# A change to a kernel

A Trainium2 kernel in raw Bass. Each change is traced through the code before it is run; then its result is given, and at the end why.

## The inputs

From the reference program:

~~~python
D_MODEL = 1024
BATCH = 1
SEQ = 256
DEPTH = 2
DEC_BATCH = 8
DEC_SEQ = 8
PAST_LEN = 2048
PAGE_SIZE = 128
D_MIX = 2 * D_MODEL
HG_WIDTH = D_MIX // 2
HG_KDIM = 128
HG_HEADS = HG_WIDTH // HG_KDIM
HG_VDIM = HG_WIDTH // HG_HEADS
HG_CHUNK = 32
LB_FLOOR = 1e-30
M_DINNER = D_MIX - HG_WIDTH
M_HEADDIM = 64
M_HEADS = M_DINNER // M_HEADDIM
M_DSTATE = 128
M_GROUPS = 2
CONV_W = 4
CONV_DIM = M_DINNER + 2 * M_GROUPS * M_DSTATE
M_CHUNK = 64
DT_MIN = 0.001
DT_MAX = 0.1
D_FF = 2816
EPS = 1e-6
PROJ_SIZES = (HG_HEADS * HG_KDIM, HG_HEADS * HG_KDIM, HG_HEADS * HG_VDIM, HG_HEADS * HG_VDIM, M_DINNER, CONV_DIM, M_HEADS)
D_PROJ = sum(PROJ_SIZES)
PROJ_SPLITS = tuple(int(s) for s in np.cumsum(PROJ_SIZES)[:-1])
kernel_name = "hymba_hgrn2_mamba2_macaron_step"
_drawn_inputs = setup_inputs
def setup_inputs(seed: int = 0) -> dict:
    key = jax.random.key(seed)
    ks = jax.random.split(key, 24)
    f32 = jnp.float32
    def nrm(k, shape, fan):
        return jax.random.normal(k, shape, f32) * (fan ** -0.5)
    def gauss(k, shape, s=1.0):
        return jax.random.normal(k, shape, f32) * s
    dt = jnp.exp(jax.random.uniform(ks[9], (DEPTH, M_HEADS), f32) * (math.log(DT_MAX) - math.log(DT_MIN)) + math.log(DT_MIN))
    return {
        "x_prompt": gauss(ks[0], (BATCH, SEQ, D_MODEL)),
        "x_sample": gauss(ks[1], (DEC_BATCH, DEC_SEQ, D_MODEL)),
        "state_hgrn": gauss(ks[2], (DEPTH, DEC_BATCH, HG_HEADS, HG_KDIM, HG_VDIM), 0.5),
        "state_ssm": gauss(ks[3], (DEPTH, DEC_BATCH, M_HEADS, M_HEADDIM, M_DSTATE), 0.5),
        "state_conv": gauss(ks[4], (DEPTH, DEC_BATCH, CONV_W - 1, CONV_DIM)),
        "w_in": nrm(ks[5], (DEPTH, D_MODEL, D_PROJ), D_MODEL),
        "hg_lb_logits": gauss(ks[6], (DEPTH, HG_HEADS * HG_KDIM)),
        "conv_w": nrm(ks[7], (DEPTH, CONV_W, CONV_DIM), CONV_W),
        "conv_b": gauss(ks[8], (DEPTH, CONV_DIM), 0.02),
        "dt_bias": dt + jnp.log(-jnp.expm1(-dt)),
        "a_log": jnp.log(jax.random.uniform(ks[10], (DEPTH, M_HEADS), f32, minval=1.0, maxval=16.0)),
        "d_skip": 1.0 + gauss(ks[11], (DEPTH, M_HEADS), 0.1),
        "hg_norm_w": 1.0 + gauss(ks[12], (DEPTH, HG_WIDTH), 0.05),
        "ssm_norm_w": 1.0 + gauss(ks[13], (DEPTH, M_DINNER), 0.05),
        "w_out": nrm(ks[14], (DEPTH, D_MIX, D_MODEL), D_MIX),
        "ffn1_w_gate": nrm(ks[15], (DEPTH, D_MODEL, D_FF), D_MODEL),
        "ffn1_w_up": nrm(ks[16], (DEPTH, D_MODEL, D_FF), D_MODEL),
        "ffn1_w_down": nrm(ks[17], (DEPTH, D_FF, D_MODEL), D_FF),
        "ffn2_w_gate": nrm(ks[18], (DEPTH, D_MODEL, D_FF), D_MODEL),
        "ffn2_w_up": nrm(ks[19], (DEPTH, D_MODEL, D_FF), D_MODEL),
        "ffn2_w_down": nrm(ks[20], (DEPTH, D_FF, D_MODEL), D_FF),
        "norm_gain": 1.0 + gauss(ks[21], (DEPTH, 6, D_MODEL), 0.05),
    }
def setup_inputs(seed=0):
    import zlib
    import numpy as np
    out = dict(_drawn_inputs(seed))
    spreads = {}
    factors = {}
    for name, (base, spread) in spreads.items():
        noise = np.random.default_rng([zlib.crc32(name.encode()), seed]).standard_normal(out[name].shape)
        drawn = base * np.exp(spread * noise) if base else spread * noise
        out[name] = __import__('jax').numpy.asarray(drawn.astype(out[name].dtype))
    for name, factor in factors.items():
        out[name] = (out[name] * factor).astype(out[name].dtype)
    return out
~~~

## The kernel

This version passes the check below. Parts that the changes do not touch are left out, as marked.

~~~python
from contextlib import ExitStack
import concourse.bass as bass
from concourse import mybir
F32 = mybir.dt.float32
F32R = mybir.dt.float32r
I32 = mybir.dt.int32
U8 = mybir.dt.uint8
ACT = mybir.ActivationFunctionType
ALU = mybir.AluOpType
ds = bass.ds
P = 128
LAYERS = 2
D = 1024
DT_ = D // P
# ... lines 15 to 17 left out
T = SEQ + NS
FF = 2816
FT = FF // P
KD = 128
HH_ = 8
HG = 4
MH, HD = 16, 64
PAIRS = MH // 2
CT = 12
# ... lines 27 to 29 left out
XBW = PADP + NB * PADS
# ... lines 31 to 39 left out
U_IN = U_DOWN1 + FT // 2
U_OUT = U_IN + 26
U_UP2 = U_OUT + 8
U_DOWN2 = U_UP2 + FT
UNITS = U_DOWN2 + FT // 2
# ... lines 45 to 49 left out
C_GAIN, C_HGN, C_SSN, C_CB, C_CW, C_LBF, C_OML, C_DSK, C_DTB, C_A, C_END = (
# ... lines 51 to 53 left out
TILES = ((0, 128), (128, 128), (256, 64))
TURNS = (0, 2, 1)
SPARE = ((0, 0, 192), (1, 192, 128))
ENTRY, END = (7, 0, 1, 2, 3, 4, 5, 6), tuple(range(DT_))
SPLIT_AT = (0, 8, 12)
# ... lines 59 to 61 left out
    def __init__(self, ctx, nc, name, per_layer, before=0):
        self.sem = ctx.enter_context(nc.semaphore(name))
        self.per_layer, self.before = per_layer, before
    def after(self, l, n):
        return l * self.per_layer + (n + self.before)
# ... lines 67 to 69 left out
def build(nc, a, o, ctx):
# ... lines 71 to 80 left out
    X, at = place("X", [P, DT_, T], F32, at)
    at_xh = at
    XH, at = place("XH", [P, DT_, T], F32R, at)
    at_xl = at
    XL, at = place("XL", [P, DT_, T], F32R, at)
    at_hh = at
    HH, at = place("HH", [P, FT, T], F32R, at)
    at_hl = at
    HL, at = place("HL", [P, FT, T], F32R, at)
# ... lines 90 to 93 left out
    ONES, at = place("ONES", [P, P], F32, at)
# ... lines 95 to 104 left out
    EPST, at = place("EPST", [P, 1], F32, at)
# ... lines 106 to 109 left out
    DTR, _ = place("DTR", [P, T], F32, at_cumt)
    RINV, at = place("RINV", [P, T], F32, at)
    WDT, at = place("WDT", [P, DT_, 32], F32, at)
    DSEL, at = place("DSEL", [P, MH], F32, at)
# ... lines 114 to 119 left out
    XROW, e = place("XROW", [P, 3, D], F32, arena)
# ... lines 121 to 132 left out
    MS, e = place("MS", [P, DT_, T], F32, arena)
    SQ, e = place("SQ", [P, DT_, T], F32, e)
# ... lines 135 to 139 left out
    YROW, _ = place("YROW", [P, 3, D], F32, at_sg)
# ... lines 141 to 144 left out
    PRE1, _ = place("PRE1", [P, HG, T], F32, at_hh + 8 * T * 4)
    KF1, _ = place("KF1", [P, HG, T], F32, at_hh + 12 * T * 4)
    QF1, _ = place("QF1", [P, HG, T], F32, at_hl + 8 * T * 4)
    VF1, _ = place("VF1", [P, HG, T], F32, at_hl + 12 * T * 4)
    GO1, _ = place("GO1", [P, HG, T], F32, at_hl + 4 * T * 4)
# ... lines 150 to 152 left out
    SQO, _ = place("SQO", [P, HG, T], F32, at_w)
    FS, _ = place("FS", [P, HG, T], F32, at_w)
    RTO, _ = place("RTO", [P, T], F32, at_w + HG * T * 4)
    QM, _ = place("QM", [P, 2, HG, P], F32, e)
    VF0, e = place("VF0", [P, HG, T], F32, e)
    PROJ = ((PRE0, KF0, QF0, VF0, GO0), (PRE1, KF1, QF1, VF1, GO1))
# ... lines 159 to 175 left out
    ACC0, _ = place("ACC0", [P, 4, XBW], F32, at_acc)
# ... lines 177 to 183 left out
    Z, _ = place("Z", [P, PAIRS, T], F32, at_hl + 8 * T * 4)
# ... lines 185 to 191 left out
    CS, _ = place("CS", [P, CT, 27], F32, at_ktok)
# ... lines 193 to 205 left out
    ST, _ = place("ST", [P, 2, 2, 2, P], F32, ebt)
# ... lines 207 to 215 left out
    SQS, _ = place("SQS", [P, PAIRS, T], F32, at_xb)
    PS = ctx.enter_context(nc.psum_tensor("PS", [P, 8, 512], F32))
# ... lines 218 to 235 left out
    lo_ready = sig("lo_ready", UNITS, 2)
    unit_done = sig("unit_done", UNITS, 2)
    par_ready = sig("par_ready", 1)
    presq_ready = sig("presq_ready", 24)
    bank_done = sig("bank_done", 3 * (DT_ - 1))
    postsq_ready = sig("postsq_ready", 3 * DT_)
    sqsum_ready = sig("sqsum_ready", 3 * (DT_ - 2))
# ... lines 243 to 248 left out
    xl_ready = sig("xl_ready", 20)
# ... lines 250 to 276 left out
    hs_in = tuple(sig(f"hs_in{s}", 2 * 16 * n) for s, n in enumerate(SLOT_HEADS))
    hs_stored = tuple(sig(f"hs_stored{s}", 2 * 16 * n, 16) for s, n in enumerate(SLOT_HEADS))
# ... lines 279 to 297 left out
    dsel_ready = sig("dsel_ready")
    ah_ready = sig("ah_ready", 8)
    al_ready = sig("al_ready", 8)
    fs_ready = sig("fs_ready", 2)
    dtp_ready = sig("dtp_ready", 1)
    dtr_ready = sig("dtr_ready", 1)
    dturn_ready = sig("dturn_ready", 1)
# ... lines 305 to 335 left out
    ms_in = tuple(sig(f"ms_in{s}", 16 * n) for s, n in enumerate((3, 3, 2)))
    ms_stored = tuple(sig(f"ms_stored{s}", 16 * n, 16) for s, n in enumerate((3, 3, 2)))
# ... lines 338 to 354 left out
    sstat_ready = sig("sstat_ready", 1)
    sroot_ready = sig("sroot_ready", 2)
# ... lines 357 to 364 left out
    def unit(u0, i=None, step=2):
        if i is None:
            return u0 % 2, u0, u0 // 2
        return u0 % 2, i * step + u0, i * (step // 2) + u0 // 2
    @block.sync
    def _(sp):
        sp.dma_start(XROW[:, 0:2, :], a["x_prompt"][0].rearrange("(n p) d -> p n d", p=P)).then_inc(x_rows_in.sem, 16)
        sp.dma_start(XROW[0:NS, 2, :], a["x_sample"].rearrange("b t d -> (b t) d")).then_inc(x_rows_in.sem, 16)
        def fetch_columns(l, w, u, c0):
            slot, n, _ = u
            sp.wait_ge(lo_ready.sem, lo_ready.after(l, n) + (1 - 2))
            src = w[ds(l, 1), :, ds(c0, 256)].rearrange("o (k p) c -> p (o k) c", p=P)
            sp.dma_start(RAW[:, slot, :].rearrange("p (k c) -> p k c", c=256), src).then_inc(raw_landed[slot].sem, 16)
        def fetch_rows(l, w, u, r0):
            slot, n, _ = u
            sp.wait_ge(lo_ready.sem, lo_ready.after(l, n) + (1 - 2))
            src = w[ds(l, 1), ds(r0, 256), :].rearrange("o (k p) c -> p (o k) c", p=P)
            sp.dma_start(RAW[:, slot, :].rearrange("p (k c) -> p k c", c=D), src).then_inc(raw_landed[slot].sem, 16)
# ... lines 383 to 402 left out
        for l in range(LAYERS):
            ffn(l, U_UP1, U_DOWN1, "ffn1_w_gate", "ffn1_w_up", "ffn1_w_down")
            for g in range(2):
                for c, c0 in enumerate((COL_F, COL_Q, COL_V, COL_GO)):
                    for s in range(2):
                        fetch_columns(l, a["w_in"], unit(U_IN + 2 * c + s, g, 8), g * 512 + (c0 + 256 * s))
            for first, n, c0 in ((U_IN + 16, 3, COL_X), (U_IN + 22, 2, COL_Z)):
# ... lines 410 to 416 left out
            for i in range(3):
                fetch_rows(l, a["w_out"], unit(U_OUT + i), i * 256)
            sp.wait_ge(xc_ready.sem, xc_ready.after(l, 2))
            ssm_state_in(l, 2)
            for i in range(PAIRS):
# ... lines 422 to 424 left out
                if i == 4:
                    fetch_rows(l, a["w_out"], unit(U_OUT + 3), 3 * 256)
            for i in range(2):
                fetch_rows(l, a["w_out"], unit(U_OUT + 4, i), i * 512 + 1024)
                fetch_rows(l, a["w_out"], unit(U_OUT + 5, i), i * 512 + 1280)
# ... lines 430 to 437 left out
    def _(pool):
# ... lines 439 to 443 left out
        nc.gpsimd.tensor_tensor(DSEL[:], IDENT[:, 0:MH], IDENT[:, 32:32 + MH], ALU.add).then_inc(dsel_ready.sem, 1)
        for j in (2, 3):
            pool.wait_ge(dsel_ready.sem, j - 1)
            nc.gpsimd.tensor_tensor(DSEL[:], DSEL[:], IDENT[:, 32 * j:32 * j + MH], ALU.add).then_inc(dsel_ready.sem, 1)
# ... lines 448 to 459 left out
        def hgrn(l, g):
            if g == 0:
                pool.wait_ge(unit_done.sem, unit_done.after(l, U_IN + 1))
# ... lines 463 to 465 left out
            one = ONES[:, 0:1].rearrange("p (a b) -> p a b", a=1).broadcast_to([P, HG, T])
# ... lines 467 to 491 left out
        def mamba(l):
            pool.wait_ge(xb_ready.sem, xb_ready.after(l, 12))
            pool.wait_ge(upd_ready.sem, upd_ready.after(l, 8))
            nc.gpsimd.tensor_tensor(CS[:, :, 0:3], XB[:, :, SEQ:PADP],
                                    ONES[:, 0:1].rearrange("p (a b) -> p a b", a=1).broadcast_to([P, CT, 3]),
# ... lines 497 to 510 left out
            for j, n in enumerate(TURNS):
                tn = TILES[n][1]
# ... lines 513 to 553 left out
    def _(act):
        def copy(out, in_, scale=1.0):
            return nc.scalar.activation(out, in_, ACT.Copy, scale=scale)
        def split_hi(l, u):
            slot, n, k = u
            act.wait_ge(raw_landed[slot].sem, raw_landed[slot].after(l, k * 16 + 16))
            act.wait_ge(unit_done.sem, unit_done.after(l, n) + (1 - 2))
            copy(WH[:, slot, :], RAW[:, slot, :]).then_inc(hi_ready.sem, 1)
        def ahead(u):
            return u[0], u[1] + 2, u[2] + 1
        with nc.allow_non_contiguous_dma("small parameter rows"):
# ... lines 565 to 573 left out
            for n, name in enumerate(("dt_bias", "a_log", "d_skip")):
                act.dma_start(PROWC[:, n, :, :], a[name].rearrange("(o l) h -> o l h", o=1)).then_inc(params_in.sem, 16)
        act.wait_ge(const_step.sem, 2)
        for s in (s2_stored, *hs_stored, *ms_stored, *sp_stored):
            copy(FREE[:], EPST[:]).then_inc(s.sem, 16)
            act.wait_ge(s.sem, 16)
        for n in (0, 2):
            t0, tn = TILES[n]
            act.wait_ge(x_turned.sem, n + 1)
            copy(X[:, :, t0:t0 + tn],
# ... lines 584 to 588 left out
        split_hi(0, unit(0))
        def x_of(l, i, n):
            act.wait_ge(x_ready.sem, x_ready.after(l, 8 * i + n - 7) if i or l else x_ready.before)
        def inverse_root(l, n, to, ps):
            act.wait_ge(stat_ready.sem, stat_ready.after(l, n))
            nc.scalar.activation(to, ps, ACT.Ln, bias=EPST[:], scale=1.0 / D).then_inc(root_ready.sem, 1)
            act.wait_ge(root_ready.sem, root_ready.after(l, n))
            nc.scalar.activation(RINV[:], RINV[:], ACT.Exp, scale=-0.5).then_inc(rinv_ready.sem, 1)
        def pre_norm(l, i):
            to, ready = (HH, ah_ready) if i == 1 else (XH, xh_ready)
            for n, k in enumerate(ENTRY):
                x_of(l, i, n)
                copy(to[:, k], X[:, k], gain(l, 2 * i, k)).then_inc(ready.sem, 1)
                nc.scalar.activation(SQ[:, k], X[:, k], ACT.Square).then_inc(presq_ready.sem, 1)
                if n == 3:
# ... lines 604 to 612 stand in the diff
            nc.scalar.preload_act_table_set("natural_log_exp_and_others")
            for m in range(DT_):
                if m < DT_ - 1:
                    act.wait_ge(bank_done.sem, bank_done.after(l, 7 * i + m + 1))
                else:
                    act.wait_ge(unit_done.sem, unit_done.after(l, last_unit + 1))
                nc.scalar.activation(SQ[:, m], PS[:, m, 0:T], ACT.Square).then_inc(postsq_ready.sem, 1)
            inverse_root(l, 2 * i + 2, RINV[:].rearrange("p (b t) -> p b t", b=2), PS[:, 0:2, T:T + HALF_T])
        def ffn(l, f, up, down):
            def pair(j, par, gate, up_):
                act.wait_ge(unit_done.sem, unit_done.after(l, gate[1]) + 1)
                split_hi(l, ahead(gate))
                act.wait_ge(gr_ready.sem, gr_ready.after(l, j) + 1)
                nc.scalar.activation(SG[:, par], SG[:, par], ACT.Silu).then_inc(sg_ready.sem, 1)
                split_hi(l, ahead(up_))
                act.wait_ge(h_ready.sem, h_ready.after(l, j) + 1)
                copy(HH[:, ds(j * 2 - 22 * f, 2), :], HF[:, par]).then_inc(hh_ready.sem, 1)
# ... lines 630 to 632 left out
            act.wait_ge(unit_done.sem, unit_done.after(l, up + 20) + 1)
            split_hi(l, unit(up + 22))
            act.wait_ge(gr_ready.sem, gr_ready.after(l, 11 * f + 11))
            nc.scalar.activation(SG[:, 0], SG[:, 0], ACT.Silu).then_inc(sg_ready.sem, 1)
            split_hi(l, unit(up + 23))
            act.wait_ge(h_ready.sem, h_ready.after(l, 11 * f + 11))
            copy(HH[:, 20:22, :], HF[:, 0]).then_inc(hh_ready.sem, 1)
            with act.Fori(0, 4) as i:
                split_hi(l, unit(down + 2, i))
                split_hi(l, unit(down + 3, i))
            split_hi(l, unit(down + 10))
            if f == 0:
                split_hi(l, unit(down + 11))
            elif l + 1 < LAYERS:
                split_hi(l + 1, unit(0))
# ... lines 648 to 652 left out
                          ).then_inc(hs_in[s].sem, 16)
        def projected(l, g, c):
            u = unit(U_IN + 8 * g + c)
            act.wait_ge(unit_done.sem, unit_done.after(l, u[1]) + 1)
            if g == 0 and c:
                split_hi(l, ahead(u))
            b = 6 if g else 2 * (c % 4)
            ps = PS[:, b:b + 2, 0:T]
            h = slice(2 * (c % 2), 2 * (c % 2) + 2)
            pre, kf, qf, vf, go = PROJ[g]
            if c < 2:
                if g == 0:
# ... lines 665 to 670 stand in the diff
            elif c < 4:
                if g == 0 and c == 2:
                    return
                copy(qf[:, h], ps, QSCALE).then_inc(q_ready.sem, 1)
            elif c < 6:
                copy(vf[:, h], ps).then_inc(v_ready.sem, 1)
            else:
                nc.scalar.activation(go[:, h], ps, ACT.Silu).then_inc(go_ready.sem, 1)
            if g:
                split_hi(l, ahead(u))
        def conv_input(l, j):
            u = unit(U_IN + 16 + j)
            act.wait_ge(unit_done.sem, unit_done.after(l, u[1]) + 1)
# ... lines 684 to 688 left out
            split_hi(l, ahead(u))
        def values(l, g):
            for j, n in enumerate(TURNS):
                tn = TILES[n][1]
                act.wait_ge(vturn_ready.sem, vturn_ready.after(l, g * 3 + j + 1))
                copy(VTOK[0:tn, n, :], PS[0:tn, 4 + j % 2, :]).then_inc(vtok_ready.sem, 1)
        def newest_tap(l, q):
# ... lines 696 to 699 left out
            for c in range(4):
                k = 4 * q + c
                nc.scalar.activation(ACC[q][:, c, 0:CVW], XB[:, k, CW - 1:XBW], ACT.Identity, bias=col(C_CB + k),
                                     scale=col(C_CW + 3 * CT + k)).then_inc(acc_ready.sem, 1)
# ... lines 704 to 709 left out
        def gate(l, j):
            u = unit(U_IN + 22 + j)
            act.wait_ge(unit_done.sem, unit_done.after(l, u[1]) + 1)
            b = 4 if j == 1 else 6
            nc.scalar.activation(Z[:, 2 * j:2 * j + 2, :], PS[:, b:b + 2, 0:T], ACT.Silu).then_inc(z_ready.sem, 1)
            split_hi(l, ahead(u))
        def hgrn(l, g):
# ... lines 717 to 733 left out
            for j, n in enumerate(TURNS):
                tn = TILES[n][1]
# ... lines 736 to 758 left out
            nc.scalar.activation(RTO[:], PS[:, 4, 0:T], ACT.Ln, bias=EPST[:], scale=1.0 / KD).then_inc(oroot_ready.sem, 1)
            act.wait_ge(oroot_ready.sem, oroot_ready.after(l, g + 1))
            nc.scalar.activation(RTO[:], RTO[:], ACT.Exp, scale=-0.5).then_inc(orinv_ready.sem, 1)
# ... lines 762 to 769 left out
            copy(HH[:, 4 * g:4 * g + 4, :], SQO[:]).then_inc(ohh_ready.sem, 1)
# ... lines 771 to 773 left out
        def softplus(l):
            nc.scalar.preload_act_table_set("natural_log_exp_and_others")
            for f in range(2):
                for r, n in ROWS:
# ... lines 778 to 780 left out
                    else:
                        act.wait_ge(dt_exp.sem, dt_exp.after(l, 2))
                        nc.scalar.activation(DTW[r, 3, n], DTW[r, 2, n], ACT.Ln, bias=1.0).then_inc(dt_exp.sem, 1)
        def mamba(l):
# ... lines 785 to 788 left out
            for k, (r, n) in enumerate(ROWS):
# ... lines 790 to 818 left out
            def tokens(j):
                n = TURNS[j]
                tn = TILES[n][1]
# ... lines 822 to 826 left out
            last_gate = unit(U_IN + 25)
            act.wait_ge(unit_done.sem, unit_done.after(l, last_gate[1]) + 1)
# ... lines 829 to 835 left out
            for i in range(PAIRS):
# ... lines 837 to 841 left out
                if i:
                    act.wait_ge(y_ready.sem, y_ready.after(l, i))
                for s in range(2):
                    for h in range(2):
                        c = P * s + HD * h
                        copy(YX[:, s, h], PS[:, 1, c:c + HD], ECX[:, s, 2 * i + h:2 * i + h + 1]).then_inc(yx_ready.sem, 1)
                act.wait_ge(sp_stored[i % 2].sem, sp_stored[i % 2].after(l, i // 2 * 16))
                copy(SP[:, i % 2], PS[:, 1, 2 * P:3 * P]).then_inc(spn_ready.sem, 1)
                if i + 1 < PAIRS:
                    decays(i + 1)
                if i == 1:
                    split_hi(l, ahead(last_gate))
            nc.scalar.preload_act_table_set("natural_log_exp_and_others")
# ... lines 855 to 877 stand in the diff
                          ).then_inc(wdt_in.sem, 16)
            pre_norm(l, 0)
            ffn(l, 0, U_UP1, U_DOWN1)
            post_norm(l, 0, U_DOWN1 + 10)
            act.dma_start(CROW[:], a["state_conv"][ds(l, 1)].rearrange("o b j (q c) -> (o b j q) c", q=4)).then_inc(crow_in.sem, 16)
            pre_norm(l, 1)
            for c in range(8):
                projected(l, 0, c)
                if c == 2:
                    softplus(l)
            for g in range(2):
                hgrn(l, g)
            mamba(l)
            post_norm(l, 1, U_OUT + 7)
# ... lines 892 to 900 left out
    def _(dve):
        V = nc.vector
        def split_lo(l, u):
            slot, n, _ = u
            dve.wait_ge(hi_ready.sem, hi_ready.after(l, n) + 1)
            V.tensor_tensor(WL[:, slot, :], RAW[:, slot, :], WH[:, slot, :].bitcast(F32), ALU.subtract).then_inc(lo_ready.sem, 1)
        def ahead(u):
            return u[0], u[1] + 2, u[2] + 1
        for s in (lo_ready, h_ready):
# ... lines 910 to 915 left out
        V.memset(ONES[:], 1.0).then_inc(const_step.sem, 1)
        V.memset(EPST[:], EPS).then_inc(const_step.sem, 1)
# ... lines 918 to 947 left out
        t0, tn = TILES[1]
        dve.wait_ge(x_turned.sem, 2)
        V.tensor_copy(X[:, :, t0:t0 + tn],
# ... lines 951 to 980 left out
        dve.wait_ge(lb_step.sem, 10)
        V.tensor_scalar(PALL[:, :, C_LBF:C_LBF + 8], LBW[:, 0:2], LB_FLOOR, None, ALU.max).then_inc(lb_step.sem, 1)
        V.tensor_scalar(PALL[:, :, C_OML:C_OML + 8], LBW[:, 0:2], -1.0, 1.0, ALU.mult, ALU.add).then_inc(lb_step.sem, 1)
        V.tensor_scalar(PALL[:, :, C_A:C_A + MH], PALL[:, :, C_A:C_A + MH], -1.0, None, ALU.mult).then_inc(lb_step.sem, 1)
        dve.wait_ge(lb_step.sem, 13)
        dve.wait_ge(params_done.sem, 8)
        def pre_norm(l):
            dve.wait_ge(rinv_ready.sem, rinv_ready.after(l, 3))
            def low(c):
                dve.wait_ge(xh_ready.sem, xh_ready.after(l, SPLIT_AT[1] + c + 1))
                V.tensor_tensor(XL[:, 2 * c:2 * c + 2], XN[:, 2 * c:2 * c + 2], XH[:, 2 * c:2 * c + 2].bitcast(F32),
                                ALU.subtract).then_inc(xl_ready.sem, 1)
# ... lines 993 to 1000 stand in the diff
        def low_gained(l, i, n):
            k = ENTRY[n]
            if i == 1:
                dve.wait_ge(ah_ready.sem, ah_ready.after(l, n + 1))
            else:
                dve.wait_ge(xh_ready.sem, xh_ready.after(l, SPLIT_AT[i] + n + 1))
            hi, lo = (HH, HL) if i == 1 else (XH, XL)
            V.scalar_tensor_tensor(lo[:, k], X[:, k], gain(l, 2 * i, k), hi[:, k].bitcast(F32), ALU.mult, ALU.subtract
                                   ).then_inc((al_ready if i == 1 else xl_ready).sem, 1)
        def post_norm(l, i, last_unit):
            for m in range(1, DT_ - 1):
                dve.wait_ge(postsq_ready.sem, postsq_ready.after(l, 8 * i + m + 1))
# ... lines 1013 to 1019 left out
            def scale(n):
# ... lines 1021 to 1026 left out
            scale(0)
            for n in range(DT_):
                if n + 1 < DT_:
                    scale(n + 1)
# ... lines 1031 to 1033 left out
            low(DT_ - 1)
            if i < 2:
                split_lo(l, unit(last_unit + 2))
            elif l + 1 < LAYERS:
                split_lo(l + 1, unit(1))
        def ffn(l, f, up, down):
            def pair(j, par, hl, gate, up_):
                dve.wait_ge(rinv_ready.sem, rinv_ready.after(l, 4 * f + 1))
                dve.wait_ge(unit_done.sem, unit_done.after(l, gate[1]) + 1)
# ... lines 1043 to 1045 left out
                split_lo(l, ahead(gate))
                dve.wait_ge(sr_ready.sem, sr_ready.after(l, j) + 1)
                dve.wait_ge(unit_done.sem, unit_done.after(l, up_[1]) + 1)
                V.tensor_tensor(HF[:, par], SR[:, par], PS[:, 4 * par + 2:4 * par + 4, 0:T], ALU.mult).then_inc(h_ready.sem, 1)
                split_lo(l, ahead(up_))
                dve.wait_ge(hh_ready.sem, hh_ready.after(l, j) + 1)
                V.tensor_tensor(HL[:, hl, :], HF[:, par], HH[:, hl, :].bitcast(F32), ALU.subtract).then_inc(hl_ready.sem, 1)
# ... lines 1053 to 1056 left out
            with dve.Fori(0, 4) as i:
                split_lo(l, unit(down + 2, i))
                split_lo(l, unit(down + 3, i))
            split_lo(l, unit(down + 10))
            if f == 0:
                split_lo(l, unit(down + 11))
            elif l + 1 < LAYERS:
                split_lo(l + 1, unit(0))
# ... lines 1065 to 1107 left out
        def hgrn(l, g):
            PRE, KF, QF, _, GO = PROJ[g]
            def beside(place):
                for j, half in HALVES[place]:
                    if half and j <= LAST_UNIT[g]:
                        split_lo(l, ahead(unit(U_IN + 8 + 8 * g + j)))
            if g:
                first_weighted(l, g)
            for i, m in enumerate(LEVELS, 1):
                w1, w2 = halves(W[:, i % 2], m)
                k1, _ = halves(KF[:], m)
                _, q2 = halves(QF[:], m)
                s1, _ = halves(SUF[:], m)
# ... lines 1121 to 1162 left out
            dve.wait_ge(go_ready.sem, go_ready.after(l, g * 2 + 2))
            for j in range(2):
                dve.wait_ge(obc_ready.sem, obc_ready.after(l, g * 2 + j + 1))
                h = slice(2 * j, 2 * j + 2)
                V.tensor_tensor(GO[:, h], GO[:, h], PS[:, 4:6, 0:T], ALU.mult).then_inc(gor_ready.sem, 1)
            dve.wait_ge(gor_ready.sem, gor_ready.after(l, g * 2 + 2))
            for h in range(HG):
                V.scalar_tensor_tensor(SQO[:, h], PS[:, h, 0:T], col(C_HGN + 4 * g + h), GO[:, h],
                                       ALU.mult, ALU.mult).then_inc(ohg_ready.sem, 1)
            beside(13)
            dve.wait_ge(ohh_ready.sem, ohh_ready.after(l, g + 1))
            c = slice(4 * g, 4 * g + 4)
# ... lines 1175 to 1182 stand in the diff
        def dt_first(l):
            dve.wait_ge(dturn_ready.sem, dturn_ready.after(l, 1))
            for r, n in ROWS:
                V.tensor_tensor(DTW[r, 0, n], PS[r, 0, T:T + 48].rearrange("p (n h) -> p n h", h=MH)[:, n],
                                PAR[r, C_DTB:C_DTB + MH].rearrange("p (o h) -> p o h", o=1).broadcast_to([r.stop, n.stop - n.start, MH]),
                                ALU.add).then_inc(dt_step.sem, 1)
            dve.wait_ge(dt_step.sem, dt_step.after(l, 2))
            for r, n in ROWS:
                V.scalar_tensor_tensor(DTW[r, 1, n], DTW[r, 0, n], -1.0, DTW[r, 0, n], ALU.mult, ALU.min).then_inc(dt_step.sem, 1)
        def dt_rest(l):
            def step(k, f):
                dve.wait_ge(dt_step.sem, dt_step.after(l, 2 * k))
# ... lines 1195 to 1207 left out
        def spans(l, i):
# ... lines 1209 to 1213 left out
            for n, (t0, tn) in enumerate(TILES):
                for h in range(2):
                    q = V.tensor_scalar(ST[:, i % 2, n, h] if n < 2 else STS[:, i % 2, h], PS[0:tn, 4 + h, t0:t0 + tn],
# ... lines 1217 to 1219 left out
        def mamba(l):
            for q in (1, 2):
                for j in range(3):
                    older_tap(l, q, j)
                split_lo(l, ahead(unit(U_IN + 22 + q)))
            spans(l, 0)
            for j, n in enumerate(TURNS):
                tn = TILES[n][1]
# ... lines 1228 to 1233 left out
            for j, n in enumerate(TURNS):
                tn = TILES[n][1]
# ... lines 1236 to 1250 left out
            for i in range(PAIRS):
# ... lines 1252 to 1259 left out
                if i == 3:
                    split_lo(l, ahead(unit(U_IN + 25)))
                dve.wait_ge(y_ready.sem, y_ready.after(l, i + 1))
                V.scalar_tensor_tensor(XC[:, i], XC[:, i], col(C_DSK + i), PS[:, 0, 0:T], ALU.mult, ALU.add).then_inc(ydone.sem, 1)
            dve.wait_ge(z_ready.sem, z_ready.after(l, 4))
            dve.wait_ge(ydone.sem, ydone.after(l, PAIRS))
            for g in range(2):
                V.tensor_tensor(Z[:, 4 * g:4 * g + 4], XC[:, 4 * g:4 * g + 4], Z[:, 4 * g:4 * g + 4], ALU.mult).then_inc(yz_ready.sem, 1)
            for g in range(2):
                dve.wait_ge(sqs_ready.sem, sqs_ready.after(l, g + 1))
                s = SQS[:, 4 * g:4 * g + 2]
                V.tensor_tensor(s, s, SQS[:, 4 * g + 2:4 * g + 4], ALU.add).then_inc(sqssum_ready.sem, 1)
# ... lines 1272 to 1288 stand in the diff
            dve.wait_ge(par_ready.sem, par_ready.after(l, 1))
            if l == 0:
                split_lo(l, unit(0))
                for n in range(DT_):
                    low_gained(l, 0, n)
                split_lo(l, unit(1))
            ffn(l, 0, U_UP1, U_DOWN1)
            post_norm(l, 0, U_DOWN1 + 10)
            pre_norm(l)
            for c in range(8):
                if c == 1:
                    first_projected(l)
                if c == 2:
                    u = unit(U_IN + 2)
                    dve.wait_ge(unit_done.sem, unit_done.after(l, u[1]) + 1)
# ... lines 1304 to 1309 stand in the diff
                    dt_first(l)
                if c == 4:
                    dt_rest(l)
                if c == 5:
                    decays(l, 0)
                if c == 6:
                    first_weighted(l, 0)
            for g in range(2):
                hgrn(l, g)
            mamba(l)
            post_norm(l, 1, U_OUT + 7)
            ffn(l, 1, U_UP2, U_DOWN2)
            post_norm(l, 2, U_DOWN2 + 10)
    @block.tensor
    def _(pe):
        pe.wait_ge(consts_done.sem, 1)
        pe.wait_ge(x_rows_in.sem, 32)
        for n, (t0, tn) in enumerate(TILES):
            for k in range(DT_):
# ... lines 1329 to 1335 left out
        pe.matmul(PS[:, 7, PROWC_AT:PROWC_AT + 6 * MH], ONES[0:1, :], PROWC[:].rearrange("p n l h -> p (n l h)"), start=True, stop=True
                  ).then_inc(params_turned.sem, 1)
        pe.wait_ge(x_ready.sem, x_ready.before)
        for _ in range(2):
            pe.matmul(PS[:, 5, 0:8], ONES[:], ONES[:, 0:8], start=True, stop=True).then_inc(unit_done.sem, 1)
        def dense(out, slot, c, hi, lo, first, last_):
            wh, wl = WH[:, slot, c:c + P], WL[:, slot, c:c + P]
            pe.matmul(out, wh, hi, start=first, stop=False)
            pe.matmul(out, wh, lo, start=False, stop=False)
            return pe.matmul(out, wl, hi, start=False, stop=last_)
        def by_columns(l, u, banks, hi=XH, lo=XL):
            slot, n, _ = u
            pe.wait_ge(lo_ready.sem, lo_ready.after(l, n) + 1)
            for s, b in enumerate(banks):
                for k in range(DT_):
                    q = dense(PS[:, b, 0:T], slot, k * 256 + s * P, hi[:, k], lo[:, k], k == 0, k == DT_ - 1)
            q.then_inc(unit_done.sem, 1)
        def by_arrival(l, u, banks, i):
            slot, n, _ = u
            pe.wait_ge(lo_ready.sem, lo_ready.after(l, n) + 1)
            hi, lo, ready, before = (HH, HL, al_ready, 0) if i == 1 else (XH, XL, xl_ready, SPLIT_AT[i])
            for n, k in enumerate(ENTRY):
                pe.wait_ge(presq_ready.sem, presq_ready.after(l, 8 * i + n + 1))
                q = pe.matmul(PS[:, 7, 0:T], ONES[:], SQ[:, k], start=(n == 0), stop=(n == DT_ - 1))
                if n == DT_ - 1:
                    q.then_inc(stat_ready.sem, 1)
                pe.wait_ge(ready.sem, ready.after(l, before + n + 1))
                for s, b in enumerate(banks):
                    q = dense(PS[:, b, 0:T], slot, k * 256 + s * P, hi[:, k], lo[:, k], n == 0, n == DT_ - 1)
            q.then_inc(unit_done.sem, 1)
        def half_unit(l, u, bank, s):
            slot, n, _ = u
            pe.wait_ge(lo_ready.sem, lo_ready.after(l, n) + 1)
            for k in range(DT_):
                q = dense(PS[:, bank, 0:T], slot, k * 256 + s * P, XH[:, k], XL[:, k], k == 0, k == DT_ - 1)
            if s:
                q.then_inc(unit_done.sem, 1)
        def by_rows(l, u, k, first=False):
            slot, n, _ = u
            pe.wait_ge(lo_ready.sem, lo_ready.after(l, n) + 1)
            for kk in range(2):
                hi, lo = ((HH[:, k + kk, :], HL[:, k + kk, :]) if isinstance(k, int) else
                          (HH[:, ds(k + kk, 1), :].rearrange("p o t -> p (o t)"), HL[:, ds(k + kk, 1), :].rearrange("p o t -> p (o t)")))
                for m in range(DT_):
                    q = dense(PS[:, m, 0:T], slot, kk * D + m * P, hi, lo, first and kk == 0, False)
            q.then_inc(unit_done.sem, 1)
        def by_rows_last(l, u, k):
            slot, n, _ = u
            pe.wait_ge(lo_ready.sem, lo_ready.after(l, n) + 1)
            for m in range(DT_):
                for kk in range(2):
                    q = dense(PS[:, m, 0:T], slot, kk * D + m * P, HH[:, k + kk, :], HL[:, k + kk, :], False, kk == 1)
                q.then_inc((bank_done if m < DT_ - 1 else unit_done).sem, 1)
        def post_stat(l, i):
            for m in (0, DT_ - 1):
# ... lines 1391 to 1394 left out
                for b in range(2):
                    q = pe.matmul(PS[:, b, T:T + HALF_T], ONES[:], SQ[:, m, b * HALF_T:(b + 1) * HALF_T], start=(m == 0), stop=(m > 0))
            q.then_inc(stat_ready.sem, 1)
        def ffn(l, f, up, down):
# ... lines 1399 to 1410 left out
            slot, n, _ = unit(down)
            pe.wait_ge(lo_ready.sem, lo_ready.after(l, n) + 1)
            for m in (4, 5, 6, 7, 0, 1, 2, 3):
                if m == 0:
                    pe.wait_ge(h_ready.sem, h_ready.after(l, 11 * f + 11))
                for kk in range(2):
                    q = dense(PS[:, m, 0:T], slot, kk * D + m * P, HH[:, kk, :], HL[:, kk, :], kk == 0, False)
            q.then_inc(unit_done.sem, 1)
            pe.wait_ge(hl_ready.sem, hl_ready.after(l, 11 * f + 10))
            with pe.Fori(0, 4) as i:
                by_rows(l, unit(down + 1, i), i * 4 + 2)
                by_rows(l, unit(down + 2, i), i * 4 + 4)
            by_rows(l, unit(down + 9), 18)
            pe.wait_ge(hl_ready.sem, hl_ready.after(l, 11 * f + 11))
            by_rows_last(l, unit(down + 10), 20)
            post_stat(l, 2 * f)
        def scores(l, g, i):
            b = 3 * (i % 2)
            lhs, rhs = (PROJ[g][1][:], PROJ[g][2][:]) if i == 0 else (W[:, i % 2], W[:, i % 2])
            for n, (t0, tn) in enumerate(TILES if i < 4 else TILES[:2]):
                for h in range(HG):
                    q = pe.matmul(PS[0:tn, b + n, h * tn:(h + 1) * tn], lhs[:, h, t0:t0 + tn], rhs[:, h, t0:t0 + tn],
                                  start=True, stop=True)
            q.then_inc(score_ready.sem, 1)
        def turn(src, n, bank, sem):
            t0, tn = TILES[n]
            for h in range(HG):
                q = pe.transpose(PS[0:tn, bank, h * KD:(h + 1) * KD], src[:, h, t0:t0 + tn], IDENT[:])
# ... lines 1439 to 1452 stand in the diff
                if c == 6:
                    pe.wait_ge(q_first.sem, q_first.after(l, 1))
                if c == 7:
                    pe.wait_ge(q_ready.sem, q_ready.after(l, 1))
                if c == 0:
# ... lines 1458 to 1466 stand in the diff
                    pe.wait_ge(wdt_zero.sem, 1)
                    for k in range(DT_):
                        j = 32 * (k % 4)
                        q = pe.matmul(PS[j:j + 32, 7, 0:T], WDT[:, k], XN[:, k], start=(k < 4), stop=(k >= 4))
                    q.then_inc(dtp_ready.sem, 1)
        def evacuated(l, u):
            return ((go_ready, 2), (fsig_ready, 4), (fsig_ready, 6), (q_ready, 2), (q_ready, 3), (v_ready, 3), (v_ready, 4), (go_ready, 3),
                    (go_ready, 4), *((xb_ready, 2 * j + 2) for j in range(6)))[u]
        def hgrn(l, g):
            def beside(place):
                for j, half in HALVES[place]:
                    if j <= LAST_UNIT[g]:
# ... lines 1479 to 1482 left out
                        half_unit(l, unit(U_IN + 8 + u), 6 + half, half)
# ... lines 1484 to 1488 left out
            for j, n in enumerate(TURNS[:2]):
# ... lines 1490 to 1516 left out
            for j, n in enumerate(TURNS):
# ... lines 1518 to 1520 left out
            for n, s in enumerate((sp1_ready, sp2_ready)):
# ... lines 1522 to 1561 left out
            for h in range(HG):
                q = pe.matmul(PS[32 * h:32 * h + 32, 4, 0:T], ONES[:, 0:32], SQO[:, h], start=True, stop=True)
# ... lines 1564 to 1573 left out
        def mamba(l):
            pe.wait_ge(gor_ready.sem, gor_ready.after(l, 4))
            by_columns(l, unit(U_IN + 23), (4, 5))
            pe.wait_ge(ohg_ready.sem, ohg_ready.after(l, 8))
            pe.wait_ge(dt_step.sem, dt_step.after(l, 20))
            for n, (t0, tn) in enumerate(TILES):
# ... lines 1580 to 1582 left out
            pe.matmul(PS[:, 1, 3 * MH:4 * MH], ONES[:], AT[:, 1, :], start=False, stop=True)
            for n, (t0, tn) in enumerate(TILES):
                tri = TRI if n < 2 else TRI8
                pe.matmul(PS[0:tn, 1, (4 + n) * MH:(5 + n) * MH], tri[:], AT[0:tn, n, :], start=True, stop=True)
                for r in range(2):
                    q = pe.matmul(PS[32 * r:32 * r + MH, 0, t0:t0 + tn], AT[0:tn, n, :], tri[:], start=True, stop=True)
# ... lines 1589 to 1600 left out
            by_columns(l, unit(U_IN + 24), (6, 7))
# ... lines 1602 to 1609 left out
            def turned(j):
                t0, tn = TILES[TURNS[j]]
                b, bb = (3, 5) if j == 1 else (0, 2)
                for k in range(10):
                    c = (k % 4) * P
                    q = pe.transpose(PS[0:tn, (b + k // 4) if k < 8 else bb, c:c + P], XC[:, k, t0:t0 + tn], IDENT[:])
                q.then_inc(xturn_ready.sem, 1)
            half_unit(l, unit(U_IN + 25), 6, 0)
# ... lines 1618 to 1620 left out
            half_unit(l, unit(U_IN + 25), 7, 1)
# ... lines 1622 to 1628 left out
            for j, n in enumerate(TURNS):
                t0, tn = TILES[n]
                b, c = ((6, 0), (6, 2 * P), (7, 0))[j]
                for g in range(2):
                    q = pe.matmul(PS[0:tn, b, c + g * P:c + g * P + tn], XC[:, 8 + g, t0:t0 + tn], XC[:, 10 + g, t0:t0 + tn],
# ... lines 1634 to 1645 left out
            for i in range(PAIRS):
# ... lines 1647 to 1682 left out
                for n, (t0, tn) in enumerate(TILES):
                    for h in range(2):
                        c = (2 * i + h) * HD
                        pe.matmul(PS[HD * h:HD * h + HD, 0, t0:t0 + tn], DTX[0:tn, n, c:c + HD],
                                  ST[:, i % 2, n, h] if n < 2 else STS[:, i % 2, h], start=(n == 0), stop=(n == 0),
                                  skip_group_check=True)
                pe.wait_ge(yx_ready.sem, yx_ready.after(l, 4 * i + 2))
                pe.matmul(PS[:, 0, P:SEQ], YX[:, 0].rearrange("p h d -> p (h d)"), IDENT[:], start=False, stop=True,
                          skip_group_check=True)
                pe.wait_ge(yx_ready.sem, yx_ready.after(l, 4 * i + 4))
                pe.matmul(PS[:, 0, SEQ:T].rearrange("p (j c) -> p j c", c=2 * SL), YX[:, 1].rearrange("p h d -> p (h d)"),
                          IDENT[:].rearrange("p (j c) -> p j c", c=32)[:, :, 0:2 * SL], start=False, stop=True,
                          skip_group_check=True).then_inc(y_ready.sem, 1)
            pe.wait_ge(ohl_ready.sem, ohl_ready.after(l, 2))
# ... lines 1697 to 1711 stand in the diff
                (by_rows if j < 3 else by_rows_last)(l, unit(U_OUT + 4 + j), 8 + 2 * j)
            post_stat(l, 1)
        for l in range(LAYERS):
            ffn(l, 0, U_UP1, U_DOWN1)
            first_heads(l)
            for g in range(2):
                hgrn(l, g)
            mamba(l)
            ffn(l, 1, U_UP2, U_DOWN2)
        for c in range(4):
            pe.wait_ge(x_ready.sem, x_ready.after(LAYERS, 0) - 6 + 2 * c)
            for kk in range(2):
                for n, (t0, tn) in enumerate(TILES):
                    d = n * 2 * P + kk * P if n < 2 else kk * P
                    q = pe.transpose(PS[0:tn, 2 * c + n // 2, d:d + P], X[:, 2 * c + kk, t0:t0 + tn], IDENT[:])
# ... lines 1727 to 1730 left out
_OUTS = (("y_prompt", (1, SEQ, D)), ("y_sample", (NB, SL, D)),
# ... lines 1732 to 1734 left out
def kernel(**inputs):
# ... lines 1736 to 1744 left out
    return tuple(r.results[0][name] for name, _ in _OUTS)
~~~

## The check

Each version is built for the chip and then run in the instruction-level simulator with its race detector on. The run must end, and the outputs must be finite and agree with the reference within bounds. A version can fail by a data race, a semaphore race, a deadlock, NaN or inf, wrong values, a read of memory that it has not written, or a refusal by the build. The simulator fills memory that was never written with NaN and refuses most reads of bytes that still belong to an earlier tile. The race detector takes semaphore waits and drains, with what follows from them, as order. Queue order serves between TensorE's matmuls and transposes, except in the row-tile case below; on another engine it does not order a compute instruction's write after an earlier compute instruction's read, whatever the distance. It also counts as data races, when nothing orders them, two engines on one PSUM bank and 32-partition quadrant, reads included; two matmuls from different row tiles of one tiling mode into one bank and quadrant; and two Pool instructions in which different Q7 cores both read or both write the same 16 partitions, the cores being counted from each operand's start partition. A wait on an engine's compute instruction covers its earlier compute instructions. Most reads of SBUF or PSUM bytes last written under another tensor's name are refused, padding included.

## Change 1, to the kernel above

~~~diff
--- before.py
+++ after.py
@@ -604,9 +604,8 @@
                     split_hi(l, unit((U_UP1, U_IN, U_UP2)[i] + 1))
             inverse_root(l, 2 * i + 1, RINV[:], PS[:, 7, 0:T])
             if i == 1:
+                split_hi(l, ahead(unit(U_IN)))
                 for c in range(4):
-                    if c == 1:
-                        split_hi(l, ahead(unit(U_IN)))
                     act.wait_ge(xn_ready.sem, xn_ready.after(l, 2 * c + 2))
                     copy(XH[:, 2 * c:2 * c + 2], XN[:, 2 * c:2 * c + 2]).then_inc(xh_ready.sem, 1)
         def post_norm(l, i, last_unit):
@@ -665,6 +664,7 @@
                     if c == 0:
                         return
                     act.wait_ge(fs_ready.sem, fs_ready.after(l, 2))
+                    act.wait_ge(dtp_ready.sem, dtp_ready.after(l, 1))
                     h, ps = slice(0, HG), FS[:]
                 nc.scalar.activation(pre[:, h], ps, ACT.Sigmoid).then_inc(fsig_ready.sem, 1)
                 nc.scalar.activation(kf[:, h], ps, ACT.Sigmoid, scale=-1.0).then_inc(fsig_ready.sem, 1)
@@ -855,23 +855,23 @@
             for g in range(2):
                 act.wait_ge(yz_ready.sem, yz_ready.after(l, g + 1))
                 nc.scalar.activation(SQS[:, 4 * g:4 * g + 4], Z[:, 4 * g:4 * g + 4], ACT.Square).then_inc(sqs_ready.sem, 1)
-            split_hi(l, unit(U_OUT + 2))
-            split_hi(l, unit(U_OUT + 3))
-            split_hi(l, unit(U_OUT + 4))
             act.wait_ge(sstat_ready.sem, sstat_ready.after(l, 1))
             for b, t, n in SPARE:
-                nc.scalar.activation(SQS[:, 0:2, t:t + n], PS[:, b:8:4, T:T + n], ACT.Ln, bias=EPST[:], scale=2.0 / D
+                nc.scalar.activation(SQS[:, 0:2, t:t + n], PS[:, b:4:2, T:T + n], ACT.Ln, bias=EPST[:], scale=2.0 / D
                                      ).then_inc(sroot_ready.sem, 1)
             act.wait_ge(sroot_ready.sem, sroot_ready.after(l, 2))
             nc.scalar.activation(SQS[:, 0:2], SQS[:, 0:2], ACT.Exp, scale=-0.5).then_inc(srinv_ready.sem, 1)
+            split_hi(l, unit(U_OUT + 2))
             act.wait_ge(co_stored.sem, co_stored.after(l, 32))
             for c in range(4):
+                if c == 2:
+                    split_hi(l, unit(U_OUT + 3))
                 act.wait_ge(ysn_ready.sem, ysn_ready.after(l, 2 * c + 2))
                 copy(HH[:, 8 + 2 * c:10 + 2 * c, :], Z[:, 2 * c:2 * c + 2]).then_inc(yh_ready.sem, 1)
             for s in ms_stored + sp_stored:
                 act.wait_ge(s.sem, s.after(l, s.per_layer))
             act.wait_ge(s2_stored.sem, s2_stored.after(l, 32))
-            for i in range(5, 9):
+            for i in range(4, 9):
                 split_hi(l, unit(U_OUT + i))
         for l in range(LAYERS):
             act.dma_start(WDT[:, :, 0:MH], a["w_in"][ds(l, 1), :, COL_DT:COL_DT + MH].rearrange("o (k p) h -> p (o k) h", p=P)
@@ -993,8 +993,8 @@
             for k in range(DT_):
                 V.scalar_tensor_tensor(XN[:, k], X[:, k], gain(l, 2, k), RINV[:], ALU.mult, ALU.mult).then_inc(xn_ready.sem, 1)
                 if k == 3:
+                    split_lo(l, ahead(unit(U_IN)))
                     low(0)
-                    split_lo(l, ahead(unit(U_IN)))
                 if k in (5, 7):
                     low(k // 2 - 1)
             low(3)
@@ -1175,8 +1175,7 @@
             V.tensor_tensor(HL[:, c, :], SQO[:], HH[:, c, :].bitcast(F32), ALU.subtract).then_inc(ohl_ready.sem, 1)
             beside(15)
         def first_projected(l):
-            dve.wait_ge(dtp_ready.sem, dtp_ready.after(l, 1))
-            V.tensor_copy(DTR[:], PS[:, 7, 0:T]).then_inc(dtr_ready.sem, 1)
+            dve.wait_ge(unit_done.sem, unit_done.after(l, U_IN + 2))
             for c in range(2):
                 V.tensor_tensor(FS[:, 2 * c:2 * c + 2], PS[:, 2 * c:2 * c + 2, 0:T],
                                 RINV[:].rearrange("p (o t) -> p o t", o=1).broadcast_to([P, 2, T]), ALU.mult).then_inc(fs_ready.sem, 1)
@@ -1272,17 +1271,18 @@
             for g in range(2):
                 dve.wait_ge(sqssum_ready.sem, sqssum_ready.after(l, g + 1))
                 V.tensor_tensor(SQS[:, 4 * g], SQS[:, 4 * g], SQS[:, 4 * g + 1], ALU.add).then_inc(sqssum_ready.sem, 1)
-            split_lo(l, unit(U_OUT + 2))
-            split_lo(l, unit(U_OUT + 3))
-            split_lo(l, unit(U_OUT + 4))
             dve.wait_ge(srinv_ready.sem, srinv_ready.after(l, 1))
             for k in range(PAIRS):
                 V.scalar_tensor_tensor(Z[:, k], Z[:, k], col(C_SSN + k), SQS[:, k // 4], ALU.mult, ALU.mult).then_inc(ysn_ready.sem, 1)
+                if k == 1:
+                    split_lo(l, unit(U_OUT + 2))
             for c in range(4):
+                if c == 2:
+                    split_lo(l, unit(U_OUT + 3))
                 dve.wait_ge(yh_ready.sem, yh_ready.after(l, c + 1))
                 V.tensor_tensor(HL[:, 8 + 2 * c:10 + 2 * c, :], Z[:, 2 * c:2 * c + 2], HH[:, 8 + 2 * c:10 + 2 * c, :].bitcast(F32),
                                 ALU.subtract).then_inc(yl_ready.sem, 1)
-            for i in range(5, 9):
+            for i in range(4, 9):
                 split_lo(l, unit(U_OUT + i))
         for l in range(LAYERS):
             V.tensor_copy(PAR[:].rearrange("p (o c) -> p o c", o=1), PALL[:, ds(l, 1), :]).then_inc(par_ready.sem, 1)
@@ -1304,6 +1304,8 @@
                     V.scalar_tensor_tensor(QF0[:, 0:2], PS[:, 4:6, 0:T], QSCALE,
                                            RINV[:].rearrange("p (o t) -> p o t", o=1).broadcast_to([P, 2, T]), ALU.mult, ALU.mult
                                            ).then_inc(q_first.sem, 1)
+                    dve.wait_ge(dtp_ready.sem, dtp_ready.after(l, 1))
+                    V.tensor_copy(DTR[:], PS[:, 7, 0:T]).then_inc(dtr_ready.sem, 1)
                 if c:
                     split_lo(l, ahead(unit(U_IN + c)))
                 if c == 2:
@@ -1439,14 +1441,6 @@
             q.then_inc(sem.sem, 1)
         def first_heads(l):
             for c in range(8):
-                if c == 3:
-                    pe.wait_ge(xl_ready.sem, xl_ready.after(l, SPLIT_AT[2]))
-                    pe.wait_ge(dtr_ready.sem, dtr_ready.after(l, 1))
-                    pe.wait_ge(fs_ready.sem, fs_ready.after(l, 1))
-                    pe.wait_ge(dsel_ready.sem, 3)
-                    for n, (t0, tn) in enumerate(TILES):
-                        q = pe.matmul(PS[0:tn, 0, T + n * MH:T + (n + 1) * MH], DTR[:, t0:t0 + tn], DSEL[:], start=True, stop=True)
-                    q.then_inc(dturn_ready.sem, 1)
                 if c == 4:
                     pe.wait_ge(dt_step.sem, dt_step.after(l, 2))
                     pe.wait_ge(fs_ready.sem, fs_ready.after(l, 2))
@@ -1458,9 +1452,19 @@
                     by_arrival(l, unit(U_IN), (0, 1), 1)
                 elif c < 3:
                     by_columns(l, unit(U_IN + c), (2 * c, 2 * c + 1), HH, HL)
+                elif c == 3:
+                    pe.wait_ge(xl_ready.sem, xl_ready.after(l, SPLIT_AT[2]))
+                    half_unit(l, unit(U_IN + c), 6, 0)
+                    pe.wait_ge(dtr_ready.sem, dtr_ready.after(l, 1))
+                    pe.wait_ge(fs_ready.sem, fs_ready.after(l, 1))
+                    pe.wait_ge(dsel_ready.sem, 3)
+                    for n, (t0, tn) in enumerate(TILES):
+                        q = pe.matmul(PS[0:tn, 0, T + n * MH:T + (n + 1) * MH], DTR[:, t0:t0 + tn], DSEL[:], start=True, stop=True)
+                    q.then_inc(dturn_ready.sem, 1)
+                    half_unit(l, unit(U_IN + c), 7, 1)
                 else:
                     by_columns(l, unit(U_IN + c), (2 * (c % 4), 2 * (c % 4) + 1))
-                if c == 1:
+                if c == 2:
                     pe.wait_ge(wdt_in.sem, wdt_in.after(l, 16))
                     pe.wait_ge(xn_ready.sem, xn_ready.after(l, 8))
                     pe.wait_ge(rinv_ready.sem, rinv_ready.after(l, 3))
@@ -1697,15 +1701,22 @@
             pe.wait_ge(ydone.sem, ydone.after(l, PAIRS))
             pe.wait_ge(spn_ready.sem, spn_ready.after(l, PAIRS))
             by_rows(l, unit(U_OUT), 0, first=True)
-            by_rows(l, unit(U_OUT + 1), 2)
-            by_rows(l, unit(U_OUT + 2), 4)
             pe.wait_ge(sqssum_ready.sem, sqssum_ready.after(l, 4))
             for g in range(2):
                 for b, t, n in SPARE:
-                    q = pe.matmul(PS[:, b + 4 * g, T:T + n], ONES[:], SQS[:, 4 * g, t:t + n], start=False, stop=True,
+                    q = pe.matmul(PS[:, b + 2 * g, T:T + n], ONES[:], SQS[:, 4 * g, t:t + n], start=False, stop=True,
                                   skip_group_check=True)
             q.then_inc(sstat_ready.sem, 1)
-            pe.wait_ge(sroot_ready.sem, sroot_ready.after(l, 2))
+            slot, n, _ = unit(U_OUT + 1)
+            pe.wait_ge(lo_ready.sem, lo_ready.after(l, n) + 1)
+            for m in (4, 5, 6, 7, 0, 1, 2, 3):
+                if m == 0:
+                    pe.wait_ge(sroot_ready.sem, sroot_ready.after(l, 2))
+                dense(PS[:, m, 0:T], slot, m * P, HH[:, 2], HL[:, 2], False, False)
+            for m in range(DT_):
+                q = dense(PS[:, m, 0:T], slot, D + m * P, HH[:, 3], HL[:, 3], False, False)
+            q.then_inc(unit_done.sem, 1)
+            by_rows(l, unit(U_OUT + 2), 4)
             by_rows(l, unit(U_OUT + 3), 6)
             for j in range(4):
                 pe.wait_ge(yl_ready.sem, yl_ready.after(l, j + 1))
~~~

### Trace

1. The hunks, in order.
- Act `pre_norm`, `i == 1`: `split_hi` of U_IN+2 moves ahead of the four XH copies.
- Act `projected`, `c == 1`, `g == 0`: a wait on `dtp_ready` is added before the sigmoids into PRE0 and KF0.
- Act `mamba` tail: the splits of U_OUT+2, +3 and +4 move later. The Ln reads `PS[:, b:4:2]` instead of `b:8:4`. The final loop starts at 4.
- DVE `pre_norm`: `split_lo` of U_IN+2 goes before `low(0)`.
- DVE `first_projected`: the dtp wait and the DTR copy leave, and a `unit_done` wait enters.
- DVE `mamba` tail: `split_lo` calls move as on Act.
- DVE `c == 2`: the dtp wait and DTR copy come after the QF0 write.
- PE `first_heads`: the dturn matmuls go between two half units of U_IN+3 (banks 6 and 7). The dtp matmuls (bank 7) go after U_IN+2.
- PE `mamba` tail: the statistics come after U_OUT, in banks 0 to 3. U_OUT+1 is written out in two loops.

2. Does the early `split_hi` of U_IN+2 close a cycle? It waits for `unit_done.after(l, U_IN+2) - 1`, which for l=0 is U_IN+3: two initial increments plus units 0 to U_IN. Unit U_IN is `by_arrival` with HH/HL, `presq_ready` and `al_ready`. It reads neither XH nor XL. Those squares precede this point on Act, and rinv is already issued, so DVE can write XN[0..3]. DVE then waits on `hi_ready` for U_IN+2, which Act gives before any XH copy. `low(0)` waits for the first XH copy, which needs `xn_ready` 2; the copy for c=1 needs 4, given by k=3. For c=2 and c=3 Act needs 6 and 8; DVE's `low(1)` at k=5 needs only copy c=1. Every wait is supplied. WL slot reuse is ordered by `hi_ready`, behind Act's `unit_done` wait.

3. Does `first_projected` still find banks 0 to 3 complete? `unit_done.after(l, U_IN + 2)` is U_IN+4 for l=0: two initial increments and units 0 to U_IN+1. Units U_IN (banks 0, 1) and U_IN+1 (banks 2, 3) are then done. PE moves on to U_IN+2 in banks 4, 5 and to dtp in bank 7, so no bank is shared.

4. Bank 7 by time: the statistic of U_IN, read by Act's Ln; dtp; DVE's copy to DTR; the second half of U_IN+3. PE waits `rinv_ready.after(l, 3)` before dtp, which follows the Ln. DVE waits `dtp_ready` before the copy. PE waits `dtr_ready` before `half_unit(..., 7, 1)`. The first half writes bank 6 only. The four dtp outputs start at partitions 0, 32, 64 and 96, each started at k<4 and finished by k+4, in separate quadrants, so the has_written clears stay apart.

5. Waits through c=1 to c=3. PE c=2 needs `lo_ready` of U_IN+2, given in `pre_norm`; dtp then needs nothing from Act's c=1 sigmoids. So Act's new `dtp_ready` wait ends. Act has already issued `split_hi(U_IN+3)` at c=1 before it, and DVE issues `split_lo(U_IN+3)` after `first_projected`. DVE at c=2 waits for unit U_IN+2, writes QF0, waits dtp, copies DTR, then waits `hi_ready` of U_IN+4. Act gives that at c=2 once unit U_IN+2 is done. `dt_first` waits `dturn_ready`; PE reaches it after half a unit with `lo_ready` of U_IN+3, `xl_ready`, `dtr_ready`, `fs_ready` 1 and `dsel_ready` 3. No cycle.

6. Is dturn safe in bank 0? It writes columns 320 to 367 with start=True. `fs_ready` 1 says DVE has read banks 0, 1. `dt_first` reads bank 0 while PE writes bank 7. PE c=4, which reuses banks 0, 1, waits `dt_step` 2. `half_unit` increments `unit_done` only for s=1, so U_IN+3 counts once, and Act's read of `PS[:, 6:8]` follows both halves.

7. dtp reads XN and WDT later than before. Which writes used to be ordered behind it? FS in `first_projected`, QF0[0:2] at c=2, and PRE0/KF0 on Act. The last pair gets the new `dtp_ready` wait. FS and QF0[0:2] are now written without it. FS is at `at_w`, but the places of XN, QF0, PRE0 and KF0 are left out. PRE0 plus KF0 is 2·5120 = 10240 bytes, just the size of XN, so the added wait fits XN lying under those two. An overlap with FS or QF0 cannot be excluded; it remains the open point. WDT's next load is issued by Act after its own dtp wait.

8. Statistics in banks 0 to 3. U_OUT runs `by_rows(..., first=True)`, whose kk=0 first matmul has start=True for each m. By the Trainium skill's page "PSUM — Partial Sum Buffer", that clears the bits of the whole 2 KiB bank on the quadrants written, here all four. The matmuls of U_OUT set only columns 0 to 319. The statistics with start=False at columns 320 to 511 (n=192) and 320 to 447 (n=128) therefore overwrite. Placement: g=0 banks 0 and 1, g=1 banks 2 and 3. Act reads b=0 as banks 0, 2 and b=1 as banks 1, 3 into SQS[:, 0:2]; the index is g both ways. The extent 320+192=512 ends with the bank.

9. Can PE meet Act's Ln in a bank? U_OUT+1's first loop writes 4, 5, 6, 7, then waits `sroot_ready` 2 at m==0, before 0 to 3. Those are outside Act's read. The second loop comes later. Weights: kk=0 at `m * P` with HH[:, 2], kk=1 at `D + m * P` with HH[:, 3], the same terms as `by_rows(..., 2)`. Each of the 16 products appears once, and `unit_done` rises once.

10. Waits in the tail. PE waits `sqssum_ready` 4 after U_OUT; DVE's adds need only Act's squares. Act then waits `sstat_ready`, gives sroot and srinv, and does `split_hi(U_OUT+2)`, which needs U_OUT done. DVE does ysn 0 and 1, then `split_lo(U_OUT+2)`: its `hi_ready` was issued before Act's `ysn_ready` waits. At c=2 Act does `split_hi(U_OUT+3)`, needing U_OUT+1 done, which needs only sroot and `lo_ready` of U_OUT+1 (DVE, i == 3). DVE asks for it after yh 1 and 2, which Act issued earlier. The final loop takes U_OUT+4 on both sides, so hi/lo order is 2, 3, 4 to 8 without gap.

11. Do the store waits block a fetch? SP's U_OUT+5 fetch needs `lo_ready` of U_OUT+3, now after `co_stored`; U_OUT+6 needs that of U_OUT+4, now after `ms_stored`, `sp_stored` and `s2_stored`. The four fetches are contiguous in the printed loop. A store queued behind them would already have hung the earlier version, since U_OUT+7 needs U_OUT+5, split after the same waits. A store ahead of them needs none of these splits as far as printed. No cycle follows.

12. Act now writes HH[:, 8..] without first waiting for unit U_OUT+2. It still has `sstat_ready`, which covers PE through U_OUT, and the `co_stored` wait. PE's units 0 to 3 of U_OUT read HH[:, 0..7] only. Some other occupants of that space are on lines left out.

13. Weighing: waits, banks and accumulate bits all close. The riskiest access is PE's later read of XN in dtp against PRE0/KF0, closed by `act.wait_ge(dtp_ready.sem, dtp_ready.after(l, 1))`. The remaining doubt is a data race with FS or QF0 if either shares bytes with XN, which no printed line shows. The forecast is a pass.

Verdict before the run: it passes the check (chance of passing: 80 in 100).

### Result

The version passed the check. It also gave the right result on a Trainium2 chip.

## Why change 1 passed

A near version failed with a data race:

~~~text
PsumBankConflict: PSUM bank conflict (core 0): Activation READ(PS) and the earlier PE WRITE(PS) both use PSUM bank 0, partitions 0-31, and nothing orders them: the earlier instruction is PE instruction #3625 and engine Activation is only synchronized with PE instructions through #3622.
Prior Instruction I-7936 :  PE Matmult out=[dt.float32@PS_set:[[4096, 128], [1, 320]]] in=[dt.float32r@HH_52_set+640:[[7040, 128], [1, 320]], dt.float32r@WL_56_set:[[4096, 128], [1, 128]]] start_tensor_calc=False stop_tensor_calc=False tile_size=(128, 128) tile_position=(0, 0) 
[cut]
~~~

From that version to this one:

~~~diff
--- before.py
+++ after.py
@@ -858,5 +858,5 @@
             act.wait_ge(sstat_ready.sem, sstat_ready.after(l, 1))
             for b, t, n in SPARE:
-                nc.scalar.activation(SQS[:, 0:2, t:t + n], PS[:, b:8:4, T:T + n], ACT.Ln, bias=EPST[:], scale=2.0 / D
+                nc.scalar.activation(SQS[:, 0:2, t:t + n], PS[:, b:4:2, T:T + n], ACT.Ln, bias=EPST[:], scale=2.0 / D
                                      ).then_inc(sroot_ready.sem, 1)
             act.wait_ge(sroot_ready.sem, sroot_ready.after(l, 2))
@@ -1705,8 +1705,16 @@
             for g in range(2):
                 for b, t, n in SPARE:
-                    q = pe.matmul(PS[:, b + 4 * g, T:T + n], ONES[:], SQS[:, 4 * g, t:t + n], start=False, stop=True,
+                    q = pe.matmul(PS[:, b + 2 * g, T:T + n], ONES[:], SQS[:, 4 * g, t:t + n], start=False, stop=True,
                                   skip_group_check=True)
             q.then_inc(sstat_ready.sem, 1)
-            by_rows(l, unit(U_OUT + 1), 2)
+            slot, n, _ = unit(U_OUT + 1)
+            pe.wait_ge(lo_ready.sem, lo_ready.after(l, n) + 1)
+            for m in (4, 5, 6, 7, 0, 1, 2, 3):
+                if m == 0:
+                    pe.wait_ge(sroot_ready.sem, sroot_ready.after(l, 2))
+                dense(PS[:, m, 0:T], slot, m * P, HH[:, 2], HL[:, 2], False, False)
+            for m in range(DT_):
+                q = dense(PS[:, m, 0:T], slot, D + m * P, HH[:, 3], HL[:, 3], False, False)
+            q.then_inc(unit_done.sem, 1)
             by_rows(l, unit(U_OUT + 2), 4)
             by_rows(l, unit(U_OUT + 3), 6)
~~~

The easiest place to break is the `mamba` tail. PE puts the statistics in columns from T upward of banks that U_OUT+1 also writes, and Act reads them with `ACT.Ln`. In the near version the read was `PS[:, b:8:4, ...]` (banks 0, 4 and 1, 5), and `by_rows(l, unit(U_OUT + 1), 2)` followed the statistics at once. The message shows this pair in bank 0: PE #3625 reads HH at +640 (`HH[:, 2]`) with a WL operand, the third matmul of `dense` at m = 0. Act was synchronized only through #3622, likely the last statistic, by `sstat_ready`.

The deciding rule comes from the check and the message: two engines on one bank and quadrant need an order, even at different columns. The Trainium skill's "PSUM — Partial Sum Buffer" says such a pair also collides on trn2.

This version puts the statistics in banks 0 to 3 (`b + 2 * g`), reads `b:4:2`, writes banks 4 to 7 first, and waits for `sroot_ready` at `if m == 0` before banks 0 to 3. The kernel before the change had the Ln under the same kind of order: `sroot_ready.after(l, 2)` was waited for right after the statistics, before U_OUT+3.

The trace in hindsight. The forecast was right. Steps 8 and 9 decided it: statistics in banks 0 to 3, first loop on 4 to 7, and the `sroot_ready` wait before bank 0. Step 7 left open whether FS or QF0 shares bytes with XN, since the places are left out; the pass shows no such race in the simulator. Step 11's store order and step 12's other occupants of HH[:, 8..] also rested on left-out lines; the pass settles them for the simulator's check. The chip result was right as well.

To carry over. When PSUM statistics move ahead of a matmul unit that writes the same banks, list the banks the other engine reads and find, for each, the wait for that read before the unit's first write to it; disjoint columns do not help.
